# A change to a kernel

A Trainium2 kernel in raw Bass. Each change is traced through the code before it is run; then its result is given, and at the end why.

## The inputs

From the reference program:

~~~python
D_MODEL = 1024
BATCH = 1
SEQ = 256
DEPTH = 2
CTX_LEN = 256
GRID_W = 64
N_MOD = 6
RMS_EPS = 1e-6
NEG_INF = -1e30
D_POOL = D_MODEL // 2
POOL_WINDOWS = (2, 4, 8, 16)
D_POOL_GROUP = D_POOL // len(POOL_WINDOWS)
NA_HEAD_DIM = 64
D_NA = D_MODEL - D_POOL
NA_HEADS = D_NA // NA_HEAD_DIM
WIN_R = 8
WIN_C = 16
D_IN_EVEN = D_POOL + 3 * D_NA
RW_HEAD = 64
RW_HEADS = D_MODEL // RW_HEAD
DECAY_LORA = 64
AAA_LORA = 64
GATE_LORA = 128
GN_EPS = 64e-5
D_FF = 4 * D_MODEL
HEAD_DIM = 64
ROPE_DIM = HEAD_DIM // 4
ROPE_THETA = 500000.0
NORM_EPS = 1e-6
NEG_INF_2 = -1e30
FORCE_SCORE = 1e6
MOBA_HEADS = D_MODEL // (2 * HEAD_DIM)
MOBA_BLOCK = 256
MOBA_TOPK = 3
MOBA_QCHUNK = 32
DIFF_HEADS = D_MODEL // (4 * HEAD_DIM)
DIFF_VDIM = 2 * HEAD_DIM
DIFF_QCHUNK = 128
MOBA_W = MOBA_HEADS * HEAD_DIM
DIFF_QK_W = DIFF_HEADS * 2 * HEAD_DIM
DIFF_V_W = DIFF_HEADS * DIFF_VDIM
EVEN_IN = 3 * MOBA_W + 2 * DIFF_QK_W + DIFF_V_W
EVEN_MIX = MOBA_W + DIFF_V_W
NSA_GROUP = 4
CMP_BLOCK = 32
def setup_inputs(seed=0):
    out = dict(first_inputs(seed))
    for name, value in second_inputs(seed + 1).items():
        if name != "x":
            out[name + "_2"] = value
    return out
def setup_inputs(seed=0):
    import zlib
    import numpy as np
    out = dict(_drawn_inputs(seed))
    spreads = {}
    factors = {'ev_rpb': 8.0,
     'rw_w1': 8.0,
     'rw_w2': 8.0,
     'rw_a0': 3.521,
     'rw_a1': 4.479,
     'rw_a2': 4.112,
     'rw_kk': 3.099,
     'rw_lnb': 8.0,
     'norm1_g_2': 8.0,
     'norm2_g_2': 4.039,
     'final_g_2': 2.894,
     'ev_lambda_2': 8.0,
     'ev_subln_g_2': 8.0,
     'od_cmp_pos_2': 6.59,
     'od_cmp_b1_2': 8.0,
     'od_cmp_b2_2': 8.0,
     'moe_bg_2': 8.0,
     'moe_be_2': 8.0}
    for name, (base, spread) in spreads.items():
        noise = np.random.default_rng([zlib.crc32(name.encode()), seed]).standard_normal(out[name].shape)
        drawn = base * np.exp(spread * noise) if base else spread * noise
        out[name] = jnp.asarray(drawn.astype(out[name].dtype))
    for name, factor in factors.items():
        out[name] = (out[name] * factor).astype(out[name].dtype)
    return out
~~~

## The kernel

This version passes the check below. Parts that the changes do not touch are left out, as marked.

~~~python
import numpy as np
import concourse.bass as bass
from concourse import mybir
from contextlib import ExitStack
FP32 = mybir.dt.float32
FP32R = mybir.dt.float32r
INT32 = mybir.dt.int32
ALU = mybir.AluOpType
ACT = mybir.ActivationFunctionType
AX = mybir.AxisListType
P = 128
D = 1024
KT = D // P
SEQ = 256
CTX, X = 0, 1
HD = 64
# ... lines 17 to 24 left out
N_CMP = (SEQ - 32) // 16 + 1
# ... lines 26 to 34 left out
for _n, _w in (("ident", 128), ("ones", 128), ("block_ones", 128), ("swap", 128), ("cos", 256), ("sin", 256),
               ("causal", 128), ("cmp_mask", 2 * N_CMP), ("cmp_live", 2),
               ("order", 2 * 128), ("first_level", 2 * 64), ("later_levels", 2 * 5 * 64), ("ident64", 64),
               ("scan_keep", 512), ("tie", 4), ("eps", 2), ("heads", 30)):
    _const(_n, _w)
N_CONST = sum(w for _, w in CONST_COLS.values())
def constants():
    c = {}
    i = np.arange(P)
    c["ident"] = np.eye(P)
    c["ones"] = np.ones((P, P))
    c["block_ones"] = (i[:, None] // HD == i[None, :] // HD).astype(np.float64)
# ... lines 47 to 50 left out
    for p in range(P):
        d = p % HD
# ... lines 53 to 75 left out
    c["eps"] = np.broadcast_to(np.array([RMS_EPS, GN_EPS]), (P, 2))
    c["heads"] = (np.arange(30)[None, :] == 14 + i[:, None] // HD)
# ... lines 78 to 123 left out
def weight_blocks(a):
# ... lines 125 to 131 left out
    def quarters(w):
        return [b for q in range(4) for b in cols(np.asarray(w)[q * D:(q + 1) * D])]
    def halves(w):
        return list(np.asarray(w).reshape(2, KT, P, 256).transpose(0, 2, 1, 3).reshape(2, P, SLOT))
    def wide(w):
        return [np.asarray(w).reshape(2, P, D).transpose(1, 0, 2).reshape(P, SLOT)]
# ... lines 138 to 155 left out
    taken = dict.fromkeys(g, 0)
# ... lines 157 to 183 left out
def small_weights(a):
    tall = lambda w: np.asarray(w).reshape(KT, P, P).transpose(1, 0, 2).reshape(P, D)
    pair = lambda w: tall(np.concatenate([np.asarray(w)[0, 0], np.asarray(w)[0, 1]], 1))
    stack = lambda w: np.asarray(w)[0].reshape(P, D)
# ... lines 188 to 205 left out
    row, col = t // GRID_W, t % GRID_W
# ... lines 207 to 216 left out
        self.at = {}
# ... lines 218 to 223 left out
        self.own = (None, 0)
        self.counter = None
        self.at_block = 0
        self.taken = {}
# ... lines 228 to 231 left out
    def step(self, *event, by=1, sem=None):
        s = sem or self.counter
        self.count[s] = self.count.get(s, 0) + by
        self.own = (s, self.count[s])
        if event:
            self.mark(*event)
        return self.semaphore(s), by
    def mark(self, *event):
        assert event not in self.events.at, event
        self.events.at[event] = self.own
    def wait_ge(self, name, value):
        if name is not None and self.reached.get(name, 0) < value:
            self.reached[name] = value
            self.eng.wait_ge(self.semaphore(name), value)
def bass_two_blocks(nc, weights, consts, params, small, bias, pool_inv, x_t, out_t, events):
    ctx = ExitStack()
    with ctx:
# ... lines 249 to 253 left out
        def after(*event):
            if not events.known:
                return None, 0
            return events.known[event]
# ... lines 258 to 265 left out
        ps = ctx.enter_context(nc.psum_tensor("banks", [P, 8, 512], FP32))
        def cn(name, a=0, w=None, rows=slice(0, P)):
            at, width = CONST_COLS[name]
            return CN[rows, at + a:at + (a + w if w else width)]
        def pr(name, a=0, w=None, rows=slice(0, P)):
            at, width = PARAM_COLS[name]
            return PR[rows, at + a:at + (a + w if w else width)]
        def area(at, *dims):
            n = int(np.prod(dims))
            assert at + n <= ARENA, (at, dims)
            v = arena[:, at:at + n]
            if len(dims) == 1:
                return v
            names = "abcd"[:len(dims)]
            return v.rearrange(f"p ({' '.join(names)}) -> p {' '.join(names)}", **dict(zip(names, dims)))
        def psum(bank, a=0, w=512, rows=slice(0, P)):
            return ps[rows, bank, a:a + w]
# ... lines 283 to 335 left out
        def slot(j, k, width, a=0, w=None, rows=slice(0, P)):
            at = (j % N_SLOTS) * SLOT + k * width + a
            return ring[rows, at:at + (w or width)]
        bank_state = {"next": 0, "holder": [None] * 8, "open": list(range(7))}
        def take_bank(pe, key, banks=None):
            pool = banks or bank_state["open"]
            b = pool[bank_state["next"] % len(pool)]
            bank_state["next"] += 1
            if bank_state["holder"][b] is not None:
                pe.wait_ge(*after("taken", *bank_state["holder"][b]))
            bank_state["holder"][b] = key
            events.where[key] = b
            return b
        def bank_of(key):
            return events.where_known.get(key, 0)
# ... lines 351 to 371 left out
        class Splits:
# ... lines 373 to 416 left out
            def tokens(self, pe, j, key):
                b = take_bank(pe, key)
                for tt_ in range(2):
                    t = slice(tt_ * P, (tt_ + 1) * P)
# ... lines 421 to 514 left out
        def mod_vectors(v, m, chunks=range(6)):
# ... lines 516 to 518 left out
            M = MOD[m]
# ... lines 520 to 528 left out
            for chunk in chunks:
                vecs = mod_vecs(m, 4 * chunk)
                t, s = slice(chunk * KT, (chunk + 1) * KT), slice(vecs[0], vecs[-1] + 1)
                b = bias_at[:, t].unsqueeze(2).to_broadcast([P, KT, len(vecs)])
# ... lines 533 to 535 left out
            for chunk in chunks:
                if chunk in gains:
# ... lines 538 to 540 left out
                    nc.vector.scalar_tensor_tensor(part, part, plus, g.unsqueeze(2).to_broadcast([P, KT, len(vecs)]),
# ... lines 542 to 549 left out
        def load_table(act, fn):
            act.wait_ge(*after("consts"))
            act.wait_ge(*act.own)
            nc.scalar.activation(TOUCH[:, 0:1], cn("eps", 0, 1), fn).then_inc(*act.step())
        def rms_scalar(act, key, src, segs, inputs, meanwhile=None):
# ... lines 555 to 562 left out
            load_table(act, ACT.Sqrt)
            act.wait_ge(*after("sums", key))
            nc.scalar.activation(RS[:, segs[0]:segs[-1] + 1, :],
                                 psum(bank_of(("sums", key)), 0, w).rearrange("p (s t) -> p s t", t=SEQ),
                                 ACT.Sqrt, bias=cn("eps", 0, 1), scale=1.0 / D).then_inc(*act.step("taken", "sums", key))
# ... lines 568 to 635 left out
        def root_scalar(act, key, seg, at=0):
            act.wait_ge(*after("sums", key, seg))
            nc.scalar.activation(RS[:, seg, :], psum(bank_of(("sums", key, seg)), at, SEQ), ACT.Sqrt,
                                 bias=cn("eps", 0, 1), scale=1.0 / D).then_inc(*act.step("root", key, seg))
# ... lines 640 to 669 left out
        def shifted_scalar(act, key, m, half, seg):
            act.wait_ge(*after("mod_ready", m, mod_part(m, half)))
            for k in range(KT):
                act.wait_ge(*after("scaled", key, k, seg))
                nc.scalar.activation(HT[:, seg, k, :], HT[:, seg, k, :], ACT.Identity,
                                     bias=mod_col(m, 3 * half, k, seg)).then_inc(*act.step("h", key, k, seg))
# ... lines 676 to 683 left out
        def high_scalar(act, key, m, half, todo, segs):
            act.wait_ge(*after("mod_ready", m, mod_part(m, half)))
            place = split_places(key, segs)
            for k in range(KT):
                for seg in todo:
                    act.wait_ge(*after("scaled", key, k, seg))
                    nc.scalar.activation(place(k, seg)[0], HT[:, seg, k, :], ACT.Identity,
                                         bias=mod_col(m, 3 * half, k, seg)).then_inc(*act.step("h_rounded", key, k, seg))
# ... lines 692 to 704 left out
        def normed_residual_vector(v, key, m, half, seg, x=XT):
# ... lines 706 to 708 left out
            r = RS[:, seg, :].unsqueeze(1).to_broadcast([P, 2, SEQ])
# ... lines 710 to 763 left out
        def seg_of(segs):
            return slice(segs[0], segs[-1] + 1)
# ... lines 766 to 785 left out
        def fill(u, b):
            w = 512 if u < RAISE else 256
            nc.tensor.matmul(psum(b, 0, w), cn("ones"), cn("ident", 0, w), start=True, stop=True)
        def att_tensor(pe, A, then=None, first_turned=None):
# ... lines 790 to 807 left out
            def transposes(u):
# ... lines 809 to 811 left out
                for n in range(0, len(blocks), 4):
                    b = take_bank(pe, (A.name, "turned", u, n // 4))
                    for i, (col, w) in enumerate(blocks[n:n + 4]):
                        ins = nc.tensor.transpose(psum(b, i * P, P, slice(0, w)), S[:, u % A.slots, col:col + w], cn("ident"))
                    ins.then_inc(*pe.step(A.name, "turned", u, n // 4))
            def values(units):
# ... lines 818 to 827 left out
                for i, (col, w) in enumerate(blocks):
                    for u in units:
                        rows, vs = A.values(u)
                        ins = nc.tensor.matmul(psum(b, 0, P, rows), vs[i], T[0:w, u % 2, i * P:(i + 1) * P],
# ... lines 832 to 861 left out
        def att_vector_parts(v, A, between={}):
            v.stage(A.name)
            S, T, M = att_places(A)
            N = A.slots
            v.wait_ge(*after(*A.place_free))
            def maxima(u):
# ... lines 868 to 870 left out
                for i, (n, col, dst, w, mask, *times) in enumerate(A.pieces(u)):
# ... lines 872 to 874 left out
                    if times:
# ... lines 876 to 878 left out
                        if mask is not None:
                            mask = mask.unsqueeze(1).to_broadcast([P, m, w])
# ... lines 881 to 889 left out
                if A.side_by_side:
                    m, w = len(maps), maps[0][1]
                    nc.vector.tensor_reduce(M[:, u % N, 3:3 + m], s[:, 0:m * w].rearrange("p (m c) -> p m c", c=w), AX.X,
                                            ALU.max, negate=True).then_inc(*v.step())
                else:
                    for j, (c, w) in enumerate(maps):
                        nc.vector.tensor_reduce(M[:, u % N, 3 + j:4 + j], s[:, c:c + w], AX.X, ALU.max,
# ... lines 897 to 935 left out
        def att_scalar(act, A, after_exp={}, after_turned={}):
            act.stage(A.name)
            load_table(act, ACT.Exp)
            S, T, M = att_places(A)
            N = A.slots
            def exps(u):
                act.wait_ge(*after(A.name, "max", u))
                for j, (c, w) in enumerate(A.maps(u)):
                    nc.scalar.activation(S[:, u % N, c:c + w], S[:, u % N, c:c + w], ACT.Exp,
                                         bias=M[:, u % N, 3 + j:4 + j],
                                         accum_out=M[:, u % N, 6 + j:7 + j]).then_inc(*act.step())
                act.mark(A.name, "exp", u)
            def turned(u):
# ... lines 949 to 951 left out
                for n in range(0, len(blocks), 4):
# ... lines 953 to 959 left out
                    for i, m, w in runs:
                        nc.scalar.activation(T[0:w, u % 2, (n + i) * P:(n + i + m) * P],
                                             psum(b, i * P, m * P, slice(0, w)), ACT.Copy).then_inc(*act.step())
# ... lines 963 to 989 left out
        class Attention:
# ... lines 991 to 996 left out
            pre = HD ** -0.5
# ... lines 998 to 1008 left out
        def half(h):
            return slice(HD * (h % 2), HD * (h % 2) + HD)
# ... lines 1011 to 1023 left out
        def loads_pool(g):
# ... lines 1025 to 1031 left out
            g.eng.dma_start(area(8192, 4096), bias).then_inc(*g.step("bias", by=16, sem="bias_loaded"))
# ... lines 1033 to 1049 left out
        def pool_vector(v, gi, lv):
# ... lines 1051 to 1061 left out
            elif lv == gi + 1:
                inv = PINV[:, gi].unsqueeze(1).to_broadcast([P, 2, SEQ])
# ... lines 1064 to 1074 left out
        def pool_scalar(act):
            act.stage("pooling")
            for gi in range(4):
                act.wait_ge(*after("pool", gi))
                b = bank_of(("pool", gi))
                nc.scalar.activation(CAT[:, :, gi, :], psum(b).rearrange("p (s t) -> p s t", t=SEQ), ACT.Copy,
                                     scale=pr("pool_scale", gi, 1)).then_inc(*act.step("taken", "pool", gi))
            act.mark("pool_done")
        EV_IN = Splits("ev_in", ["ev_in"], [(30656, 32704), (34752, 36800)])
        def ev_in_tensor(pe):
# ... lines 1085 to 1112 left out
            for n in range(2):
                j = EV_IN.next(pe, "ev_in")
                for seg in range(2):
                    b = take_bank(pe, ("ev_v", n, seg))
                    for half_ in range(2):
                        t = slice(half_ * P, (half_ + 1) * P)
                        for m, (x, part) in enumerate([(IN_HI, 0), (IN_HI, 1), (XLO2, 0)]):
                            for k in range(KT):
                                ins = nc.tensor.matmul(psum(b, half_ * 256, 256), x[:, seg, k, t],
# ... lines 1122 to 1152 left out
        class LatentAttention(Attention):
            name, n, base = "latent_attention", 16, ATT_A
            s_w = t_w = 512
            place_free = ("bias",)
# ... lines 1157 to 1171 left out
            def values(self, u):
                h = head_of(u)[0]
                return half(h), [VA[:, i, h * HD:(h + 1) * HD] for i in range(4)]
# ... lines 1175 to 1177 left out
        class ContextAttention(LatentAttention):
# ... lines 1179 to 1191 left out
            def values(self, u):
                h = head_of(u)[0]
                return half(h), [VA[:, i, h * HD:(h + 1) * HD] for i in range(2)]
# ... lines 1195 to 1372 left out
        VP = area(25088, 8, PAIRS, HD)
        HW, HA = area(29184, 8, 2, CHUNK), area(SMALL + 5120, 8, 2, CHUNK)
        GH = area(16384, SEQ)
        LOW = {n: area(SMALL + 1024 * i, D) for i, n in enumerate(("w1", "a1", "g1", "w2", "a2", "g2"))}
# ... lines 1377 to 1451 left out
        def mixes_vector(v):
# ... lines 1453 to 1485 left out
                        rw_out(v, "wk", [out], dve_copy)
                    v.stage("mixes")
            def removal_keys(jj):
                if jj == 0:
                    kk_root_vector(v)
                elif jj == 1:
                    removal_key_vector(v, range(KT))
# ... lines 1493 to 1498 stand in the diff
        def rw_out(q, name, tiles, copy):
            q.stage("project_" + name)
            for g in tiles:
                q.wait_ge(*after(name, g))
                w = SEQ if name == "wr" else 512
                dst = RR[:, g] if name == "wr" else KR[:, g]
                copy(dst, psum(bank_of((name, g)), 0, w)).then_inc(*q.step("taken", name, g))
                q.mark(name + "_out", g)
        def rwv_out(q, share, copy, then):
            for jj in range(4):
# ... lines 1509 to 1512 left out
                for late in range(2):
                    src = psum(b, 0, 512, half(late)).rearrange("p (t a o i) -> p t a o i", t=2, o=2, i=HD)
                    dst = VP[:, 4 * seg:4 * seg + 4].rearrange("p (t c) a i -> p t c a i", c=2)[:, :, late, 2 * jj:2 * jj + 2]
                    for odd in range(2):
                        copy(dst[half(odd)], src[:, :, :, odd, :]).then_inc(*q.step())
                q.mark("taken", "wv", jj, seg)
                if jj == 3:
# ... lines 1520 to 1534 stand in the diff
                if g == 3:
                    x_sums_tensor(pe, "n1_1", [CTX])
                    pe.stage("project_wr")
            project_tensor(pe, "wr", "wr", lambda k: MIX[0][:, X, k, :], lambda k: [("mix", "r", k)], [X], "project_wr",
                           [0, 1, 2, 3, 4, 6], context_sums)
            wk_tensor(pe)
# ... lines 1541 to 1544 left out
                for k in range(KT):
                    pe.wait_ge(*after("mix", n, k))
                    ins = nc.tensor.matmul(psum(b, 0, len(segs) * SEQ), LOW[w][:, k * P:(k + 1) * P],
                                           MIX[mix][:, seg_of(segs), k, :], start=(k == 0), stop=(k == KT - 1))
                ins.then_inc(*pe.step("low_" + n))
            low_rank("w", "w1", 0, [CTX, X])
            low_rank("a", "a1", 1, [CTX, X])
# ... lines 1552 to 1567 stand in the diff
                j = next_block(pe, "wv")
                for seg in range(2):
                    if (jj, seg) == (3, 1):
                        wkv_tensor(pe, 1)
                        pe.stage("project_wv")
                    b = take_bank(pe, ("wv", jj, seg), range(6))
                    for t in range(2):
# ... lines 1575 to 1588 left out
        def features_scalar(act):
            def squares(tiles):
                for t in tiles:
                    act.wait_ge(*after("wk_out", t))
                    nc.scalar.activation(root_of(t), KR[:, t], ACT.Square, scale=pr("kk", t, 1)).then_inc(*act.step("kk_squares", t))
# ... lines 1594 to 1617 left out
            def after_block(jj):
                if jj == 0:
                    act.wait_ge(*after("low_g"))
                    nc.scalar.activation(GH, psum(bank_of(("low_g",)), 0, SEQ), ACT.Sigmoid).then_inc(*act.step("taken", "low_g"))
                    load_table(act, ACT.Sqrt)
                    act.wait_ge(*after("taken", "kk_sum"))
                    nc.scalar.activation(HEAD_ROOT, HEAD_ROOT, ACT.Sqrt).then_inc(*act.step("kk_root"))
# ... lines 1625 to 1635 stand in the diff
            nc.vector.reciprocal(HEAD_ROOT, HEAD_ROOT).then_inc(*v.step("kk_inverse"))
        def removal_key_vector(v, tiles):
            v.wait_ge(*after("low_g"))
            v.wait_ge(*v.own)
            for t in tiles:
                v.wait_ge(*after("kk_spread", t))
                nc.vector.scalar_tensor_tensor(KK[:, t], KR[:, t], pr("kk", t, 1), psum(bank_of(("kk_spread", t))),
                                               ALU.mult, ALU.mult).then_inc(*v.step("taken", "kk_spread", t))
        DECAY = float(np.exp(-0.5))
        at = 4096
# ... lines 1646 to 1651 left out
        at = 30208
# ... lines 1653 to 1663 left out
        AR_OF = [WK["AR"], slots_area(5120, 2, PAIRS, 128)]
        XI_OF = [WK["XI"], slots_area(7168, 2, PAIRS, 64)]
        KK_FREE, KR_FREE = ([x[:, :, d * P:(d + 1) * P] for d in range(2)] for x in (KK, KR))
        def bm_of(c, d):
            return KK_FREE[d] if c >= 4 and c % 2 else WK["BM"][:, d]
        def gm_of(c, d):
            return KR_FREE[d] if c >= 4 and c % 2 else WK["GM"][:, d]
# ... lines 1671 to 1677 stand in the diff
                return c
            return 3 - c if c < 4 else 11 - c
        def flat(v):
            return v.rearrange("p a b -> p (a b)")
        def bank3(key, w=64):
            return psum(bank_of(key)).rearrange("p (a b) -> p a b", b=w)
        def pairs_matmul(pe, key, terms, width=64, pairs=range(PAIRS), ready=()):
# ... lines 1685 to 1695 left out
        def pairs_turned(pe, key, src, ready=()):
            for part in range(2):
# ... lines 1698 to 1700 left out
                for n in range(4):
                    ins = nc.tensor.transpose(psum(b, n * P, P, slice(0, 64)), src[:, 4 * part + n, :], cn("ident"))
                ins.then_inc(*pe.step(*key, part))
        def turned_out(act, key, dst):
            for part in range(2):
                act.wait_ge(*after(*key, part))
                src = psum(bank_of(key + (part,)), 0, 512, slice(0, 64)).rearrange("p (a h i) -> p a h i", h=2, i=64)
# ... lines 1708 to 1713 left out
        def wkv_tensor(pe, part):
# ... lines 1715 to 1732 left out
            def seed(c, d):
# ... lines 1734 to 1741 left out
                nc.tensor.matmul(psum(b), cn("ident"), flat(XI_OF[c % 2][:, d]), start=True, stop=True).then_inc(
# ... lines 1743 to 1846 left out
        def wkv_scalar(act, first):
# ... lines 1848 to 1854 left out
            def decays(c, d):
                E, L, C = (WK[n][:, d] for n in ("E", "L", "C"))
                act.wait_ge(*after("running", c, d))
                nc.scalar.activation(DEND[:, c % 2, d], C[:, :, 63] if d == 0 else C[:, :, 0], ACT.Exp,
                                     scale=-DECAY).then_inc(*act.step("decay_end", c, d))
                nc.scalar.activation(flat(E), flat(E), ACT.Exp, scale=-DECAY).then_inc(*act.step("before", c, d))
                nc.scalar.activation(flat(L), flat(C), ACT.Exp, scale=DECAY).then_inc(*act.step("inverse_decay", c, d))
                if c >= 4:
                    act.wait_ge(*act.own)
                    nc.scalar.activation(flat(C), flat(C), ACT.Exp, scale=-DECAY).then_inc(*act.step("decay", c, d))
# ... lines 1865 to 1888 left out
            for c in range(8):
# ... lines 1890 to 1893 left out
                for lv in range(1, LEVELS):
# ... lines 1895 to 1902 left out
                    if lv == 1 and not ahead:
                        load_table(act, ACT.Sqrt)
# ... lines 1905 to 1926 left out
        def wkv_vector(v, part):
# ... lines 1928 to 1930 left out
            def over_steps(name, d=0):
                return pr(name, d * KT, KT).unsqueeze(2).to_broadcast([P, PAIRS, 64])
            def tokens(c, d):
                return slice(place_of(c, d) * CHUNK, place_of(c, d) * CHUNK + CHUNK)
            def x_tokens(c, d):
                return slice(tokens(c, d).start - SEQ, tokens(c, d).stop - SEQ)
            def raw_in(c):
                for n, buf, bias_name in (("w", WK["L"], "w0"), ("a", WK["A"], "a0")):
                    bias_ = pr(bias_name).rearrange("p (d a) -> p a d", d=2)
                    for part in range(2):
                        own = slice(4 * part, 4 * part + 4)
                        v.wait_ge(*after(n + "_raw", c, part))
                        tt(buf[:, :, own, :].rearrange("p d a i -> p a d i"),
                           psum(bank_of((n + "_raw", c, part))).rearrange("p (a d i) -> p a d i", d=2, i=CHUNK),
                           bias_[:, own, :].unsqueeze(3).to_broadcast([P, 4, 2, CHUNK]), add).then_inc(
                               *v.step("taken", n + "_raw", c, part))
                    v.mark(n + "_in", c)
            def running(c, d):
# ... lines 1949 to 1954 left out
                else:
                    tt(E, C[:, :, 63:64].to_broadcast([P, PAIRS, 64]), C, sub).then_inc(*v.step())
# ... lines 1957 to 1994 left out
            def state(c, d):
                main = c >= 4
                S = WK["S"][:, d]
                end = DEND[:, c % 2, d].unsqueeze(2).to_broadcast([P, PAIRS, 64])
# ... lines 1999 to 2003 left out
                        nc.vector.tensor_copy(ys, src).then_inc(*v.step("taken", "y", c, d))
# ... lines 2005 to 2017 left out
            def masked(name, c, d, dst):
                w = 128 if c >= 4 else 64
                for i, pairs in enumerate(order_parts(c)):
                    n = len(pairs)
                    mask = cn("order", d * 128, w).unsqueeze(1).to_broadcast([P, n, w])
# ... lines 2023 to 2026 left out
            def first_inverse(c, d):
                XI, bm = XI_OF[c % 2][:, d], bm_of(c, d)
                I = cn("ident64").unsqueeze(1).to_broadcast([P, PAIRS, 64])
                first = cn("first_level", 64 * (1 - d), 64).unsqueeze(1).to_broadcast([P, PAIRS, 64])
# ... lines 2031 to 2066 left out
            for c in range(8):
                ahead = c < 7
                for lv in range(1, LEVELS):
                    for d in range(2):
                        mask = cn("later_levels", (d * 5 + lv - 1) * 64, 64).unsqueeze(1).to_broadcast([P, PAIRS, 64])
# ... lines 2072 to 2096 left out
                if not ahead:
                    spread_vector(v, Y_SPREAD)
                    stt(CENTRE, cn("block_ones"), -1.0 / HD, cn("ident"), mul, add).then_inc(*v.step("centre"))
# ... lines 2100 to 2109 left out
        def readout_tensor(pe):
            pe.stage("readout")
            pe.wait_ge(*after("recurrence_done"))
            for part in range(4):
                b = take_bank(pe, ("yc", part), range(6))
                for n in range(2):
                    ins = nc.tensor.matmul(psum(b, n * SEQ, SEQ), CENTRE, WK["Y"][:, 2 * part + n], start=True, stop=True)
                ins.then_inc(*pe.step("yc", part))
# ... lines 2118 to 2133 stand in the diff
                act.wait_ge(*after("yc", part))
# ... lines 2135 to 2142 stand in the diff
            for t in range(KT):
                v.wait_ge(*after("yc_square", t // 2))
                stt(YL[:, t], psum(bank_of(("yc", t // 2)), (t % 2) * SEQ, SEQ), pr("lng", t, 1), GATE[:, t],
                    ALU.mult, ALU.mult).then_inc(*v.step())
                if t % 2:
                    v.mark("taken", "yc", t // 2)
            v.wait_ge(*after("taken", "y_var"))
            nc.vector.reciprocal(Y_ROOT, Y_ROOT).then_inc(*v.step("y_inverse"))
            for part in range(4):
                two = slice(2 * part, 2 * part + 2)
                v.wait_ge(*after("y_spread", part))
                tt(YL[:, two], YL[:, two], psum(bank_of(("y_spread", part))).rearrange("p (a b) -> p a b", b=SEQ),
                   ALU.mult).then_inc(*v.step("taken", "y_spread", part))
# ... lines 2156 to 2176 left out
        VV = area(31200, 2, D)
# ... lines 2178 to 2242 left out
        class CausalAttention(Attention):
# ... lines 2244 to 2261 left out
            def values(self, u):
                h, qt = head_of(u)
                return half(h), [VV[:, i, h * HD:(h + 1) * HD] for i in range(qt + 1)]
# ... lines 2265 to 2267 left out
        class DifferentialAttention(CausalAttention):
# ... lines 2269 to 2286 left out
            def values(self, u):
                h, qt = divmod(u, 2)
                return slice(0, P), [VV[:, i, 512 + h * P:512 + (h + 1) * P] for i in range(qt + 1)]
# ... lines 2290 to 2299 left out
        def subln_scalar(act):
# ... lines 2301 to 2304 left out
            load_table(act, ACT.Sqrt)
            for h in range(4):
                act.wait_ge(*after("head_sum", h))
                nc.scalar.activation(RAW[:, 4 + h], psum(bank_of(("head_sum", h)), 0, SEQ), ACT.Sqrt,
                                     bias=cn("eps", 0, 1), scale=1.0 / P).then_inc(*act.step("taken", "head_sum", h))
# ... lines 2310 to 2319 left out
        TOK = [rounded("token_high", 0, 2, D), rounded("token_low", 4096, 2, D)]
# ... lines 2321 to 2326 left out
        YS = [rounded("slots_y_high", 0, 2, D), rounded("slots_y_low", 4096, 2, D)]
# ... lines 2328 to 2330 left out
        at = 24064
        for n, dims in (("logits", (2, 20)), ("max", (2,)), ("group", (2, 4)), ("tie", (2,)), ("less", (2, 4)),
# ... lines 2333 to 2361 left out
        def moe_tensor(pe, l):
# ... lines 2363 to 2367 left out
            for k in range(KT):
                pe.wait_ge(*after("h", f"n2_{l + 2}", k, X))
                for t in range(2):
                    tile = HT[:, X, k, t * P:(t + 1) * P]
                    n = 2 * t + k // 4
                    ins = nc.tensor.transpose(psum(turned[n], (k % 4) * P, P), tile, cn("ident"))
# ... lines 2374 to 2387 left out
            pe.wait_ge(*after("group", l))
            G = ROUTE["group"]
            nc.tensor.matmul(psum(b, 0, 4), sort_const("earlier"), G[:, 0], start=True, stop=True)
            nc.tensor.matmul(psum(b, 4, 4), sort_const("earlier"), G[:, 1], start=True, stop=False)
# ... lines 2392 to 2438 left out
            def turn(u):
                pe.wait_ge(*after("hidden", l, u))
                b = events.where[("gu", l, u)]
                for h in range(2):
                    ins = nc.tensor.transpose(psum(b, h * P, P), AE[:, u % 3, h * P:(h + 1) * P], cn("ident"))
                ins.then_inc(*pe.step("hidden_t", l, u))
            def down(u):
# ... lines 2446 to 2455 left out
                for h in range(2):
                    a_hi, a_lo = AT_HI[:, u % 3, h * P:(h + 1) * P], AT_LO[:, u % 3, h * P:(h + 1) * P]
                    for n, b in enumerate(banks):
                        at_ = h * D + n * 512
# ... lines 2460 to 2485 left out
            for n in range(3):
                b = take_bank(pe, ("places_t", l, n), range(6))
                for w in range(2 * n, min(2 * n + 2, WINDOWS)):
                    for t in range(2):
                        ins = nc.tensor.transpose(psum(b, (w % 2) * SEQ + t * P, P), PLACES[:, t, w * P:(w + 1) * P],
                                                  cn("ident"))
# ... lines 2492 to 2510 left out
        def moe_vector(v, l):
# ... lines 2512 to 2515 left out
            def step(ins):
                ins.then_inc(*v.step())
                v.wait_ge(*v.own)
# ... lines 2519 to 2525 left out
            def four(x):
                return x.unsqueeze(2).to_broadcast([P, 2, 4])
            def first_max(x, m, o, t):
                step(nc.vector.tensor_reduce(m, x, AX.X, ALU.max))
                step(tt(o, x, four(m), ALU.is_equal))
                step(tt(o, o, cn("tie").unsqueeze(1).to_broadcast([P, 2, 4]), ALU.mult))
                step(nc.vector.tensor_reduce(t, o, AX.X, ALU.max))
                tt(o, o, four(t), ALU.is_equal).then_inc(*v.step())
            first_max(GL, R["max"], R["group"], R["tie"])
            v.mark("group", l)
            v.wait_ge(*v.own)
            tt(R["less"], GL, four(R["max"]), ALU.subtract).then_inc(*v.step("group_less", l))
            step(tt(R["big"], R["logits"][:, :, 4:20].rearrange("p t (g e) -> p t g e", e=4),
                    R["group"].unsqueeze(3).to_broadcast([P, 2, 4, 4]), ALU.mult))
            step(nc.vector.tensor_reduce(R["own"], R["big"].rearrange("p t g e -> p t e g"), AX.X, ALU.add))
# ... lines 2541 to 2544 left out
            step(nc.vector.tensor_reduce(R["full"], count, AX.X, ALU.max))
            step(ts(F, count, R["full"], None, ALU.is_equal))
            step(tt(F, F, cn("tie"), ALU.mult))
            step(nc.vector.tensor_reduce(R["tie3"], F, AX.X, ALU.max))
            step(ts(F, F, R["tie3"], None, ALU.is_equal))
            step(tt(R["turns"], sort_const("turn").rearrange("p (a b) -> p a b", b=4),
                    F.unsqueeze(1).to_broadcast([P, 8, 4]), ALU.mult))
            step(nc.vector.tensor_reduce(R["starts"], R["turns"], AX.X, ALU.add))
            nc.vector.tensor_copy(FIRST_BLOCKS[:, 4 * l:4 * l + 4], R["starts"][:, 4:8]).then_inc(*v.step("first_blocks", l))
            tt(R["at"], psum(b, 0, 8).rearrange("p (a b) -> p a b", b=4),
               R["starts"][:, 0:4].unsqueeze(1).to_broadcast([P, 2, 4]), ALU.add).then_inc(*v.step("taken", "counts", l))
            v.wait_ge(*v.own)
            step(tt(R["at"], R["at"], R["group"], ALU.mult))
            step(nc.vector.tensor_reduce(R["place"], R["at"], AX.X, ALU.add))
            step(tt(R["places"], R["place"].unsqueeze(2).to_broadcast([P, 2, WINDOWS]),
                    sort_const("window").unsqueeze(1).to_broadcast([P, 2, WINDOWS]), ALU.subtract))
            def one_hot(a, n):
                slots = sort_const("slot").unsqueeze(1).unsqueeze(1).to_broadcast([P, 2, n, P])
                own = R["places"][:, :, a:a + n].unsqueeze(3).to_broadcast([P, 2, n, P])
# ... lines 2564 to 2566 left out
            for n in (0, 2, 1, 3):
                t, c = n // 2, slice((n % 2) * 512, (n % 2) * 512 + 512)
# ... lines 2569 to 2590 left out
            step(nc.vector.tensor_reduce(R["sum"], R["less"], AX.X, ALU.add))
# ... lines 2592 to 2604 left out
            def slots_low(w):
                for n, b in enumerate(y_banks(w)):
                    c = slice(n * 512, n * 512 + 512)
# ... lines 2608 to 2648 left out
        def moe_scalar(act, l):
            act.stage(f"router{l}")
            R = ROUTE
            for n in (0, 2, 1, 3):
                t, c = n // 2, slice((n % 2) * 512, (n % 2) * 512 + 512)
# ... lines 2654 to 2719 left out
        VC = area(B2 + 3244, 4, HD)
# ... lines 2721 to 2755 left out
        def od_scalar(act):
            act.stage("project_od")
            for b_, (kind, n) in enumerate(OD_BLOCKS):
                OD.high(act, b_ + OD.ahead)
                if b_ == 3:
                    for k in range(KT):
                        act.wait_ge(*after("h_low", "n1_3", k))
                        nc.scalar.activation(HT[:, X, k, :], HT[:, X, k, :], ACT.Identity,
                                             bias=mod_col(3, 0, k, X)).then_inc(*act.step("h", "n1_3", k, X))
# ... lines 2765 to 2768 left out
                elif kind == "k":
                    for i in range(2):
                        act.wait_ge(*after("odk", 2 * n + i))
                        for head, half_ in ((0, 0), (0, 1), (1, 0), (1, 1)):
                            ins = nc.scalar.activation(RK[half(half_), n, 2 * i + head],
# ... lines 2774 to 2803 left out
        def windows_vector(v):
            v.wait_ge(*after("taken", "odk", 3))
            v.wait_ge(*v.own)
            for which, src in ((0, KRT[:, 0]), (1, RK[:, 1])):
                for h in range(2):
                    for g in range(4):
                        rows = half(h)
                        base = src[rows, g, :]
                        lo = base[:, 0:240].rearrange("p (n l o) -> p l n o", l=8, o=2)[:, :, :, h]
                        hi = base[:, 16:256].rearrange("p (n l o) -> p l n o", l=8, o=2)[:, :, :, h]
                        pos = pr("cmp_pos", which * 16, 16, rows)
                        for part, s in ((0, lo), (1, hi)):
                            nc.vector.tensor_tensor(
                          BK[rows, which, 8 * part:8 * part + 8, g, :], s,
                          pos[:, 8 * part:8 * part + 8].unsqueeze(2).to_broadcast([HD, 8, N_CMP]), ALU.add).then_inc(*v.step())
            v.mark("windows")
        def compress_tensor(pe):
# ... lines 2821 to 2844 left out
            for g in range(4):
                for ft in range(2):
                    ins = nc.tensor.matmul(psum(b, g * HD, HD, slice(0, N_CMP)), HC[:, 1, ft, g * N_CMP:(g + 1) * N_CMP],
                                           w2(1, ft), start=(ft == 0), stop=(ft == 1))
            ins.then_inc(*pe.step("cmp_v2"))
        def compress_scalar(act):
            act.stage("compress")
            for which in range(2):
                for ft in range(2):
                    act.wait_ge(*after("cmp", which, ft, 1))
                    nc.scalar.activation(HC[:, which, ft], psum(bank_of(("cmp", which, ft)), 0, 4 * N_CMP),
                                         ACT.Gelu_apprx_tanh, bias=pr("cmp_b1", which * 2 + ft, 1)).then_inc(*act.step("taken", "cmp", which, ft))
                    act.mark("cmp_hidden", which, ft)
            act.wait_ge(*after("cmp_k2"))
            nc.scalar.activation(KC, psum(bank_of(("cmp_k2",)), 0, 4 * N_CMP), ACT.Identity,
                                 bias=pr("cmp_b2k")).then_inc(*act.step("taken", "cmp_k2"))
        def compress_vector(v):
            v.stage("compress")
            v.wait_ge(*after("cmp_v2"))
            r = slice(0, N_CMP)
            nc.vector.tensor_tensor(VC[r], psum(bank_of(("cmp_v2",)), 0, 256, r).rearrange("p (a b) -> p a b", b=HD),
                                    pr("cmp_b2v", rows=r).unsqueeze(1).to_broadcast([N_CMP, 4, HD]), ALU.add).then_inc(*v.step("taken", "cmp_v2"))
# ... lines 2867 to 2882 left out
        def compressed_turned(pe):
            for part in range(2):
                b = take_bank(pe, ("compressed_turned", part))
                pe.wait_ge(*after("compressed_weights"))
                for i in range(4):
                    at_ = 16 * part + 4 * i
                    ins = nc.tensor.transpose(psum(b, i * P, P), CW[:, at_:at_ + 4, :].rearrange("p a b -> p (a b)"),
                                              cn("ident"))
# ... lines 2891 to 2895 left out
        def compressed_maxima(v):
# ... lines 2897 to 2900 left out
            mask = cn("cmp_mask").rearrange("p (q n) -> p q n", n=N_CMP).unsqueeze(1).to_broadcast([P, 8, 2, N_CMP])
            for odd in range(2):
                src = psum(bank_of(("compressed", odd)), 0, 256).rearrange("p (a q n) -> p a q n", q=2, n=16)
                dst = CW[:, 16 * odd:16 * odd + 16, :].rearrange("p (a q) n -> p a q n", q=2)
                nc.vector.scalar_tensor_tensor(dst[:, :, :, 0:N_CMP], src[:, :, :, 0:N_CMP], HD ** -0.5, mask,
                                               ALU.mult, ALU.add).then_inc(*v.step("taken", "compressed", odd))
            v.wait_ge(*v.own)
            nc.vector.tensor_reduce(CM[:, 0, :], w, AX.X, ALU.max).then_inc(*v.step())
            v.wait_ge(*v.own)
            nc.vector.tensor_tensor(w, w, CM[:, 0, :].unsqueeze(2).to_broadcast([P, 32, N_CMP]), ALU.subtract).then_inc(
                *v.step("compressed_max"))
        def compressed_weights(v):
            v.wait_ge(*after("compressed_exp"))
            w = CW[:, :, 0:N_CMP]
            nc.vector.tensor_reduce(CM[:, 1, :], w, AX.X, ALU.add).then_inc(*v.step())
# ... lines 2916 to 2923 left out
            nc.vector.tensor_tensor(w, w, CM[:, 1, :].unsqueeze(2).to_broadcast([P, 32, N_CMP]), ALU.mult).then_inc(
# ... lines 2925 to 2939 left out
        class SparseAttention(Attention):
# ... lines 2941 to 2967 left out
            def values(self, u):
                h, qt = head_of(u)
                g, n = h // 4, qt + 1
                return half(h), ([VS[:, i, g * HD:(g + 1) * HD] for i in range(n)]
                                 + [VW[:, i, g * HD:(g + 1) * HD] for i in range(n)])
            def more_values(self, u):
                h, qt = head_of(u)
                block, i = divmod(compressed_place(u), 4)
                rows = slice(32 * i, 32 * i + N_CMP)
                return ((VC[rows, h // 4], CT[rows, block, :]),)
# ... lines 2978 to 3062 left out
        def _(eng):
# ... lines 3064 to 3071 left out
            load_table(act, ACT.Sqrt)
# ... lines 3073 to 3105 left out
            load_table(act, ACT.Sqrt)
# ... lines 3107 to 3110 left out
            load_table(act, ACT.Sqrt)
# ... lines 3112 to 3117 left out
            load_table(act, ACT.Sqrt)
# ... lines 3119 to 3122 left out
            load_table(act, ACT.Sqrt)
# ... lines 3124 to 3211 left out
def kernel(**inputs):
# ... lines 3213 to 3217 left out
    arrays = {
# ... lines 3219 to 3222 left out
        "bias": position_bias(a["ev_rpb"]),
# ... lines 3224 to 3226 left out
    def build(events):
        nc = bacc.Bacc("TRN2", target_bir_lowering=False, num_devices=1)
        aps = [nc.dram_tensor(n, arrays[n].shape, FP32, kind="ExternalInput").ap()
               for n in ("weights", "consts", "params", "small", "bias", "pool_inv", "x_t")]
# ... lines 3231 to 3236 left out
    return np.ascontiguousarray(out.transpose(2, 1, 0).reshape(1, SEQ, D))
~~~

## The check

Each version is built for the chip and then run in the instruction-level simulator with its race detector on. The run must end, and the outputs must be finite and agree with the reference within bounds. A version can fail by a data race, a semaphore race, a deadlock, NaN or inf, wrong values, a read of memory that it has not written, or a refusal by the build. The simulator fills memory that was never written with NaN and refuses most reads of bytes that still belong to an earlier tile.

## Change 1, to the kernel above

~~~diff
--- before.py
+++ after.py
@@ -1493,6 +1493,7 @@
                     wkv_vector(v, 0)
                 elif jj == 2:
                     wkv_vector(v, 1)
+            heads_vector(v)
             rwv_out(v, 1, dve_copy, removal_keys)
             v.mark("features")
             v.wait_ge(*v.own)
@@ -1520,15 +1521,25 @@
                     q.mark("wv_out", share)
                 q.stage("removal_key")
                 then(jj)
+        HEADS, HEAD_OF = area(16640, 142), area(16784, 16)
+        def heads_vector(v):
+            v.wait_ge(*v.own)
+            nc.vector.memset(HEADS, 0.0).then_inc(*v.step())
+            nc.vector.tensor_reduce(HEAD_OF, cn("ident").rearrange("p (g h) -> p h g", g=4)[:, 0:16], AX.X, ALU.add).then_inc(
+                *v.step())
+            v.wait_ge(*v.own)
+            nc.vector.tensor_copy(HEADS[:, 14:142].rearrange("p (g h) -> p g h", g=4)[:, :, 0:2],
+                                  cn("heads", 14, 2).unsqueeze(1).to_broadcast([P, 4, 2])).then_inc(*v.step("heads"))
         def root_of(t):
             return area(30208 + 512 * t, 512)
         def head_rows(t):
-            return cn("heads", 14 - 2 * t, 16)
-        def head_columns(t, spread):
-            return spread[:, t * P:(t + 1) * P]
+            return HEADS[:, 14 - 2 * t:14 - 2 * t + P]
+        def spread_part(t, spread, roots):
+            rows = slice(32 * (t % 4), 32 * (t % 4) + 16)
+            return spread[rows, t * P:(t + 1) * P], roots[rows]
         def spread_vector(v, spread):
             nc.vector.tensor_copy(spread.rearrange("p (a b) -> p a b", b=HD),
-                                  cn("ident", 0, 16, slice(0, 16)).unsqueeze(2).to_broadcast([16, 16, HD])).then_inc(*v.step())
+                                  HEAD_OF.unsqueeze(2).to_broadcast([P, 16, HD])).then_inc(*v.step())
         def features_tensor(pe):
             mv = lambda i, segs: (lambda k: MIX[i % 2][:, seg_of(segs), k, :])
             def context_sums(g):
@@ -1552,16 +1563,17 @@
             pe.stage("project_wv")
             def kk_sums():
                 b = take_bank(pe, ("kk_sum",), [6])
+                pe.wait_ge(*after("heads"))
                 for t in range(KT):
                     pe.wait_ge(*after("kk_squares", t))
-                    ins = nc.tensor.matmul(psum(b, 0, 512, slice(0, 16)), head_rows(t), root_of(t), start=(t == 0),
+                    ins = nc.tensor.matmul(psum(b), head_rows(t), root_of(t), start=(t == 0),
                                            stop=(t == KT - 1))
                 ins.then_inc(*pe.step("kk_sum"))
             def kk_spread(tiles):
                 for t in tiles:
                     b = take_bank(pe, ("kk_spread", t), range(6))
                     pe.wait_ge(*after("kk_inverse"))
-                    nc.tensor.matmul(psum(b), head_columns(t, SPREAD), HEAD_ROOT, start=True, stop=True).then_inc(
+                    nc.tensor.matmul(psum(b), *spread_part(t, SPREAD, HEAD_ROOT), start=True, stop=True).then_inc(
                         *pe.step("kk_spread", t))
             pe.wait_ge(*after("mix", "v", KT - 1))
             for jj in range(4):
@@ -1625,11 +1637,11 @@
                 elif jj == 1:
                     wkv_scalar(act, first=True)
             rwv_out(act, 0, act_copy, after_block)
-        HEAD_ROOT = area(30208, 512)[0:16]
-        SPREAD = area(31232, D)[0:16]
+        HEAD_ROOT = area(30208, 512)
+        SPREAD = area(31232, D)
         def kk_root_vector(v):
             v.wait_ge(*after("kk_sum"))
-            nc.vector.tensor_scalar(HEAD_ROOT, psum(bank_of(("kk_sum",)), 0, 512, slice(0, 16)), 1e-24, None, ALU.max).then_inc(
+            nc.vector.tensor_scalar(HEAD_ROOT, psum(bank_of(("kk_sum",))), 1e-24, None, ALU.max).then_inc(
                 *v.step("taken", "kk_sum"))
             spread_vector(v, SPREAD)
             v.wait_ge(*after("kk_root"))
@@ -1671,7 +1683,7 @@
         VT, GATE = KK[:, :, SEQ:], KR[:, :, SEQ:]
         RKS, YL = area(30208, KT, SEQ), area(32256, KT, SEQ)
         YSQ = area(4096, KT, SEQ)
-        Y_ROOT, Y_SPREAD, CENTRE = area(6144, SEQ)[0:16], area(6400, D)[0:16], area(7424, P)
+        Y_ROOT, Y_SPREAD, CENTRE = area(6144, SEQ), area(6400, D), area(7424, P)
         WORK_BANKS, INVERSE_BANKS = [0, 1, 2, 3, 4], [5, 6]
         def place_of(c, d):
             if d == 0:
@@ -2118,16 +2130,19 @@
             b = take_bank(pe, ("y_var",), [6])
             for t in range(KT):
                 pe.wait_ge(*after("yc_square", t // 2))
-                ins = nc.tensor.matmul(psum(b, 0, SEQ, slice(0, 16)), head_rows(t), YSQ[:, t], start=(t == 0),
+                ins = nc.tensor.matmul(psum(b, 0, SEQ), head_rows(t), YSQ[:, t], start=(t == 0),
                                        stop=(t == KT - 1))
             ins.then_inc(*pe.step("y_var"))
-            for part in range(4):
-                b = take_bank(pe, ("y_spread", part), range(6))
-                pe.wait_ge(*after("y_inverse"))
+            spread = [take_bank(pe, ("y_spread", part), range(6)) for part in range(4)]
+            pe.wait_ge(*after("y_inverse"))
+            for half_ in range(2):
                 for n in range(2):
-                    ins = nc.tensor.matmul(psum(b, n * SEQ, SEQ), head_columns(2 * part + n, Y_SPREAD), Y_ROOT,
-                                           start=True, stop=True)
-                ins.then_inc(*pe.step("y_spread", part))
+                    for part in (2 * half_, 2 * half_ + 1):
+                        t = 2 * part + n
+                        ins = nc.tensor.matmul(psum(spread[part], n * SEQ, SEQ), *spread_part(t, Y_SPREAD, Y_ROOT),
+                                               start=True, stop=True)
+                        if n:
+                            ins.then_inc(*pe.step("y_spread", part))
         def readout_scalar(act):
             act.stage("readout")
             for part in range(4):
@@ -2135,8 +2150,8 @@
                 nc.scalar.activation(YSQ[:, 2 * part:2 * part + 2], psum(bank_of(("yc", part))).rearrange(
                     "p (a b) -> p a b", b=SEQ), ACT.Square).then_inc(*act.step("yc_square", part))
             act.wait_ge(*after("y_var"))
-            nc.scalar.activation(Y_ROOT, psum(bank_of(("y_var",)), 0, SEQ, slice(0, 16)), ACT.Sqrt,
-                                 bias=cn("eps", 1, 1, slice(0, 16)), scale=1.0 / HD).then_inc(*act.step("taken", "y_var"))
+            nc.scalar.activation(Y_ROOT, psum(bank_of(("y_var",)), 0, SEQ), ACT.Sqrt,
+                                 bias=cn("eps", 1, 1), scale=1.0 / HD).then_inc(*act.step("taken", "y_var"))
         def readout_vector(v):
             v.stage("readout")
             stt, tt = nc.vector.scalar_tensor_tensor, nc.vector.tensor_tensor
~~~

### Trace

1. Hunks in order.
- `mixes_vector`: calls `heads_vector(v)` before `rwv_out(v, 1, dve_copy, removal_keys)`.
- New `HEADS = area(16640, 142)`, `HEAD_OF = area(16784, 16)`; `heads_vector` does a memset, a reduce and a copy, event `"heads"`. `head_rows` becomes 128 columns of `HEADS`; `spread_part` replaces `head_columns`; `spread_vector` copies `HEAD_OF` to 128 partitions.
- `kk_sums`: waits on `"heads"`, writes all of bank 6; `kk_spread` uses `spread_part`.
- `HEAD_ROOT`, `SPREAD` grow to 128 partitions; `kk_root_vector` reads all of bank 6.
- `Y_ROOT`, `Y_SPREAD` grow to 128 partitions.
- `readout_tensor`: `y_var` on 128 partitions; four `y_spread` banks taken first, matmuls interleaved.
- `readout_scalar`: the Sqrt covers 128 partitions.

2. Contents of the new buffers. The view `HEADS[:, 14:142]` as `(g h)`, g=4, h=32, gets `cn("heads", 14, 2)` at h=0,1. So `HEADS[p, 14+32g+j] = (p//64 == j)`. `head_rows(t)` column m reads `HEADS[14-2t+m]`, nonzero at m = 32g+2t+j. For t=0 the slice is 14:142, for t=4 it is 6:134, for t=7 it is 0:128; all inside 142. Output partition 32g+head gets the head's sum; partitions 32g+16..32g+31 get 0. `HEAD_OF[p,h] = sum_g ident[p,32g+h] = (p%32 == h)`, h<16. `SPREAD[p, a*64+b] = (p%32 == a)`. At t=5, rows 32:48, column 640+m selects head 10+m//64, matching the old `head_columns`. The arithmetic equals the old.

3. Zero rows. Do they give inf? `tensor_scalar(..., 1e-24, None, ALU.max)` gives 1e-24, root 1e-12, reciprocal 1e12. `Y_ROOT` has `bias=cn("eps", 1, 1)`, and `c["eps"]` is broadcast to `(P, 2)`. Both finite.

4. Order inside `heads_vector`. Memset and reduce write 16640..16781 and 16784..16799, disjoint. `v.wait_ge(*v.own)` then waits for the count after the reduce, which includes the memset, before the copy. `spread_vector` reads `HEAD_OF` after that wait. `kk_sums` has `pe.wait_ge(*after("heads"))`. `GH = area(16384, SEQ)` ends at 16639, one element short of `HEADS`.

5. Deadlock on `"heads"`? `heads_vector` waits only on `v.own`; everything before it on the vector queue already preceded `kk_root_vector`'s place but not necessarily `kk_sums`. The printed work before it is `rw_out(v, "wk", ...)`, which waits on `wk` matmuls issued before `kk_sums`. No cycle forms from the printed lines.

6. Lifetime of `HEADS` and `HEAD_OF`. The old operands were in `CN`, constant for the whole kernel. The new ones sit in the arena and are read twice: at `kk_sums` and `kk_root_vector`, and again after the recurrence, in `spread_vector(v, Y_SPREAD)` at c=7 and `head_rows(t)` in `y_var`. Does the recurrence overwrite 16640..16799? Its workspace begins at `at = 4096` and a second group at `at = 30208`; the sizes are on lines left out. `GATE`'s source `GH` and `VP` at 25088 are the printed neighbours, and none covers 16640. Whether `MIX`, `KK`, `KR`, `RR` or `WK` cover it is on lines left out, so nothing printed shows an overlap.

7. Wider `HEAD_ROOT`, `SPREAD`. `HEAD_ROOT` is 30208..30719, equal to `root_of(0)`; `SPREAD` is 31232..32255, equal to `root_of(2)` and `root_of(3)`. The writes come after `v.wait_ge(*after("kk_sum"))`, stepped on the last of the eight matmuls reading `root_of(t)`. The Trainium skill, TensorE: Matmul & The Clock Gate, states that matmuls start and end in program order, so that increment covers all eight. `spread_vector` finishes before `"kk_inverse"` counts, since both step the same vector counter and the wait is for the later value. `Y_ROOT` 6144..6399, `Y_SPREAD` 6400..7423, `CENTRE` from 7424: columns unchanged, and `YSQ` ends at 6143.

8. New matmul operands. `spread_part` starts both operands at partition 0, 32, 64, 96, 0, ... for t = 0, 1, 2, 3, 4, ..., K=16, output from partition 0, M=128. The same TensorE page gives row positions 0/32/64/96 as legal when they match the operands' start; both operands share `rows`. That page also warns of a quadrant 3 fault, but for a column-group bus select, not a row position. These matmuls are now row tiles, which may run concurrently.

9. Row tiles and banks, `kk_spread`. Each t takes its own bank by `take_bank(..., range(6))`; consecutive calls advance `next`, so neighbours land in different banks. A reused bank waits on `after("taken", ...)` of its holder; `("taken", "kk_spread", t)` follows the read, which follows the matmul. No two row tiles share a bank unordered.

10. Banks in the readout. With n0 = `next` at entry, `yc` takes n0..n0+3 mod 6, `y_var` takes bank 6 and advances `next` to n0+5. The spreads take n0+5, n0, n0+1, n0+2 mod 6: four distinct banks, three held by `yc` 0..2. Their `"taken"` marks come in `readout_vector`'s first loop, which waits only on `yc_square`, before `y_inverse`. Hoisting the takes creates no cycle.

11. Row tiles and banks, `y_spread`. half_=0 issues: t=0 (bank `spread[0]`, columns 0:256, rows 0:16), t=2 (`spread[1]`, 0:256, rows 64:80), t=1 (`spread[0]`, 256:512, rows 32:48), t=3 (`spread[1]`, 256:512, rows 96:112). half_=1 repeats this with t=4, 6, 5, 7 into `spread[2]`, `spread[3]`. Are t=0 and t=1 ordered? Both write all 128 partitions of one bank from different row tiles. The only waits are the takes and `after("y_inverse")`, all before the loop. t=0 carries no increment (`if n:`), and nothing waits between it and t=1. One matmul, t=2 on a third row tile, sits between; the TensorE page has tiles on distinct row groups starting about 4 ns apart and overlapping, so program order of start and end does not keep 256-column writes apart. The Trainium skill, PSUM — Partial Sum Buffer, states that different row tiles cannot access one bank at the same time, that software must synchronise them, and that such writes to one bank and quadrant raise the collision error at four or more fp32 columns. Disjoint columns do not help. The old code had both writes from rows 0:16, one row tile. This is an unordered bank conflict for each of the pairs (0,1), (2,3), (4,5), (6,7).

12. Remaining points. Each `y_spread` matmul has `start=True, stop=True`, so cleared bits lose no sum. `("y_spread", part)` is stepped once per part, at t=1, 3, 5, 7, in part order. `kk_sum` writes 512 columns, `y_var` 256, each within bank 6 and fully written before the wider reads.

13. Weighing. Values, finiteness and waits hold in steps 2 to 10. An overwrite of `HEADS` rests on unprinted lines; it would be met earlier, but nothing printed shows it. A build refusal at partition 96 has no support in the cited rule. The missing order between t=0 and t=1 in `spread[0]` is in the printed code on every schedule. The forecast is a PSUM bank conflict between row tiles in the readout, a data race.

Verdict before the run: it fails with a data race (chance of passing: 30 in 100).

### Result

The version failed with a data race.

~~~text
PsumBankConflict: PSUM bank conflict (core 0): PE WRITE(banks) and the earlier PE WRITE(banks) both use PSUM bank 4, partitions 0-31, and nothing orders them: the earlier instruction is PE instruction #8265 and engine PE is only synchronized with PE instructions through #8264. PSUM collision: two Tensor Engine matmuls from different row tiles (stationary operands at SBUF partitions 0 and 32, tiling mode 32x128) write the same PSUM bank quadrant (partitions 0-127 and 0-127) without ordering. The PE array runs different row tiles of one tiling mode concurrently; on trn2 this is NRT error 1004 (PSUM_COLLISION) at 4 or more fp32 columns per matmul and silently wrong sums at 1-2 columns.
Prior Instruction I-10621 :  PE Matmult wait:S[readout_vector]>=9 out=[dt.float32@banks_set+2048:[[4096, 128], [1, 256]]] in=[dt.float32@arena_set+6144:[[40100, 16], [1, 256]], dt.float32@arena_set+6400:[[40100, 16], [1, 128]]] start_tensor_calc=True stop_tensor_calc=True tile_size=(32, 128) tile_position=(0, 0) 
Current Instruction I-10623 :  PE Matmult out=[dt.float32@banks_set+2304:[[4096, 128], [1, 256]]] in=[dt.float32@arena_set+1289344:[[40100, 16], [1, 256]], dt.float32@arena_set+1289728:[[40100, 16], [1, 128]]] start_tensor_calc=True stop_tensor_calc=True tile_size=(32, 128) tile_position=(32, 0)  update:S[readout_tensor]++1
~~~

## Trying a fix

Step 11 found it: I-10621 and I-10623 are t=0 and t=1, stationary rows 0 and 32, both writing `spread[0]`, here bank 4 (offsets 2048 and 2304). One row tile per bank cures all four pairs; `HEADS` already fills every row group.

~~~diff
--- before.py
+++ after.py
@@ -1535,6 +1535,6 @@
         def head_rows(t):
             return HEADS[:, 14 - 2 * t:14 - 2 * t + P]
-        def spread_part(t, spread, roots):
-            rows = slice(32 * (t % 4), 32 * (t % 4) + 16)
+        def spread_part(t, tile, spread, roots):
+            rows = slice(32 * tile, 32 * tile + 16)
             return spread[rows, t * P:(t + 1) * P], roots[rows]
         def spread_vector(v, spread):
@@ -1574,5 +1574,5 @@
                     b = take_bank(pe, ("kk_spread", t), range(6))
                     pe.wait_ge(*after("kk_inverse"))
-                    nc.tensor.matmul(psum(b), *spread_part(t, SPREAD, HEAD_ROOT), start=True, stop=True).then_inc(
+                    nc.tensor.matmul(psum(b), *spread_part(t, t % 4, SPREAD, HEAD_ROOT), start=True, stop=True).then_inc(
                         *pe.step("kk_spread", t))
             pe.wait_ge(*after("mix", "v", KT - 1))
@@ -2140,5 +2140,5 @@
                     for part in (2 * half_, 2 * half_ + 1):
                         t = 2 * part + n
-                        ins = nc.tensor.matmul(psum(spread[part], n * SEQ, SEQ), *spread_part(t, Y_SPREAD, Y_ROOT),
+                        ins = nc.tensor.matmul(psum(spread[part], n * SEQ, SEQ), *spread_part(t, part, Y_SPREAD, Y_ROOT),
                                                start=True, stop=True)
                         if n:
~~~

Each readout bank is now written by one row tile, 32 * `part`, so queue order suffices, while neighbouring matmuls still use different tiles. Every row group holds the same selector and roots, so values stay. `kk_spread` keeps its rows and its banks. No wait, count or buffer changes. The remaining risk is a fault hidden behind the first: an overwrite of `HEADS` by left-out lines, or a later writer to the widened areas. That risk looks small. Chance of passing: 86 in 100.

The patched version passed the check.

The pass confirms that one row tile per bank orders the readout's writes, and that no second fault stops this build in the simulator; the patched version was not run on a chip. The patch cures the fault and adds no wait. It gives up some spread: each `half_` now alternates between two row tiles, where the change used four. `kk_spread` needs no mending, since neighbouring t take different banks and a reused bank waits on `after("taken", ...)` of its holder.

## Why change 1 failed

The rule that decides is in the Trainium skill, PSUM — Partial Sum Buffer: different row tiles may not access one bank at once, and software must order them. By that page a chip would raise the collision error at 256 columns (not run).

The kernel before the change also wrote two halves per bank with no wait between them, but both came from partitions 0:16, one row tile, so queue order was enough.

The trace in hindsight. Step 11 decided it: it listed the order of the matmuls with their banks and rows, and named the reported pair.

Steps 5 and 6 rested on left-out lines, and step 8 left partition 96 without a run. The patched version keeps the same `heads_vector` call, the same `HEADS` and `HEAD_OF` areas, and the row tile at partition 96, so deadlock, overwrite and build refusal are settled for the build and simulator. Step 9's account of `kk_spread` also holds there, with `t % 4` unchanged. The trace named no second fault.

To carry over. When matmul operands move to different 32-partition start rows, list for each PSUM bank the row tile of every matmul writing it; writes from two different row tiles of one tiling mode into one bank and quadrant need a wait or an explicit drain between them, even with disjoint columns; otherwise give them separate banks or, as the patch does, one row tile per bank.
